# A change to a kernel

A Trainium2 kernel in raw Bass. Each change is traced through the code before it is run; then its result is given, and at the end why.

## The inputs

From the reference program:

~~~python
D_MODEL = 1024
BATCH = 1
SEQ = 512
DEPTH = 2
EPS = 1e-6
ROPE_THETA = 10000.0
NEG = -1e30
TINY = 1e-30
Q_BLOCK = 128
NSA_HEADS = 8
NSA_KV_GROUPS = 2
NSA_HEAD_DIM = 64
CMP_BLOCK = 32
CMP_STRIDE = 16
CMP_HIDDEN = 4 * NSA_HEAD_DIM
SLC_BLOCK = 64
SLC_TOPK = 16
N_LOCAL_FORCED = 2
FORCE_BONUS = 1e4
SLC_Q_BLOCK = 64
WINDOW = 512
MLA_HEADS = 8
MLA_Q_LORA = 256
MLA_KV_LORA = 128
MLA_NOPE = 64
MLA_ROPE = 32
MLA_V = 64
D_FF = 4 * D_MODEL
NSA_Q_COLS = NSA_HEADS * NSA_HEAD_DIM
NSA_KV_COLS = 2 * NSA_KV_GROUPS * NSA_HEAD_DIM
NSA_GATE_COLS = 3 * NSA_HEADS
IN_SPLITS = (NSA_Q_COLS, NSA_KV_COLS, NSA_KV_COLS, NSA_KV_COLS, NSA_GATE_COLS,
             MLA_Q_LORA, MLA_KV_LORA, MLA_ROPE, D_MODEL, D_MODEL)
IN_COLS = sum(IN_SPLITS)
kernel_name = 'hybrid_nsa_mla_gated_block'
_gather_bg = jax.vmap(jax.vmap(lambda t, i: t[i]))
_drawn_inputs = setup_inputs
def setup_inputs(seed: int = 0) -> dict:
    key = jax.random.key(seed)
    ks = jax.random.split(key, 20)
    L = DEPTH
    hd = NSA_HEAD_DIM
    def nrm(k, shape, scale):
        return jax.random.normal(k, shape, jnp.float32) * scale
    def gain(k, shape):
        return 1.0 + nrm(k, shape, 0.02)
    return {
        'x': nrm(ks[0], (BATCH, SEQ, D_MODEL), 1.0),
        'attn_norm': gain(ks[1], (L, D_MODEL)),
        'w_in': nrm(ks[2], (L, D_MODEL, IN_COLS), D_MODEL ** -0.5),
        'cmp_pe': nrm(ks[3], (L, 2, CMP_BLOCK, hd), 0.1),
        'cmp_w1': nrm(ks[4], (L, 2, CMP_BLOCK * hd, CMP_HIDDEN), (CMP_BLOCK * hd) ** -0.5),
        'cmp_w2': nrm(ks[5], (L, 2, CMP_HIDDEN, hd), CMP_HIDDEN ** -0.5),
        'nsa_w_o': nrm(ks[6], (L, NSA_Q_COLS, D_MODEL), NSA_Q_COLS ** -0.5),
        'mla_q_norm': gain(ks[7], (L, MLA_Q_LORA)),
        'mla_kv_norm': gain(ks[8], (L, MLA_KV_LORA)),
        'mla_w_uq': nrm(ks[9], (L, MLA_Q_LORA, MLA_HEADS * (MLA_NOPE + MLA_ROPE)), MLA_Q_LORA ** -0.5),
        'mla_w_ukv': nrm(ks[10], (L, MLA_KV_LORA, MLA_HEADS * (MLA_NOPE + MLA_V)), MLA_KV_LORA ** -0.5),
        'mla_w_o': nrm(ks[11], (L, MLA_HEADS * MLA_V, D_MODEL), (MLA_HEADS * MLA_V) ** -0.5),
        'w_out': nrm(ks[12], (L, D_MODEL, D_MODEL), D_MODEL ** -0.5),
        'mlp_norm': gain(ks[13], (L, D_MODEL)),
        'w_up': nrm(ks[14], (L, D_MODEL, D_FF), D_MODEL ** -0.5),
        'w_down': nrm(ks[15], (L, D_FF, D_MODEL), D_FF ** -0.5),
        'final_norm': gain(ks[16], (D_MODEL,)),
    }
def setup_inputs(seed=0):
    import zlib
    import numpy as np
    out = dict(_drawn_inputs(seed))
    spreads = {}
    factors = {'attn_norm': 8.0,
     'cmp_pe': 2.711,
     'mla_q_norm': 8.0,
     'mla_kv_norm': 8.0,
     'final_norm': 2.846}
    for name, (base, spread) in spreads.items():
        noise = np.random.default_rng([zlib.crc32(name.encode()), seed]).standard_normal(out[name].shape)
        drawn = base * np.exp(spread * noise) if base else spread * noise
        out[name] = jnp.asarray(drawn.astype(out[name].dtype))
    for name, factor in factors.items():
        out[name] = (out[name] * factor).astype(out[name].dtype)
    return out
~~~

## The kernel

This version passes the check below. Parts that the changes do not touch are left out, as marked.

~~~python
from contextlib import ExitStack
import concourse.bass as bass
from concourse import mybir
F32 = mybir.dt.float32
R32 = mybir.dt.float32r
BF16 = mybir.dt.bfloat16
ACT = mybir.ActivationFunctionType
ALU = mybir.AluOpType
AX = mybir.AxisListType
P = 128
L = 2
S = 512
D = 1024
KT = D // P
QT = S // P
HD = 64
HEADS = 8
PAIRS = HEADS // 2
N_CMP = (S - 32) // 16 + 1
NC = 32
# ... lines 21 to 32 left out
UNIT = {item: u for u, item in enumerate(UNITS)}
# ... lines 34 to 42 left out
SN = {u: n for n, u in enumerate(SMALL)}
BN = {u: b for b, u in enumerate(BIG)}
NS, NB = len(SMALL), len(BIG)
# ... lines 46 to 55 left out
JOBS = NSA_JOBS + MLA_JOBS
# ... lines 57 to 59 left out
PT_STEP = 384
PT_LEN = 3 * PT_STEP + S
LAG_SUM, LAG_T, LAG_SPLIT, LAG_PV, LAG_O = 2, 4, 5, 7, 8
# ... lines 63 to 74 left out
for item, steps in ((("MLA", 1), (65, 66, 67, 71)), (("MLA", 2), (73, 74, 75, 78)), (("WA", 0), (76, 77, 79, 80)),
                    (("MLA", 3), (81, 82, 83, 86)), (("WA", 1), (84, 85, 87, 88)), (("WA", 2), (90, 91, 93, 94)),
                    (("WA", 3), (96, 97, 98, 99))):
    for piece, i in enumerate(steps):
# ... lines 79 to 141 left out
class Chain:
    def __init__(self, eng, sem):
        self.eng, self.sem, self.n = eng, sem, 0
    def restart(self):
        self.eng.sem_clear(self.sem)
        self.n = 0
    def mark(self, ins):
        ins.then_inc(self.sem, 1)
        self.n += 1
    def wait(self):
        self.eng.wait_ge(self.sem, self.n)
def build(nc, units, units_n, params, x_in, tables, cf32, cmasks, gates_dram, out):
    ctx = ExitStack()
    with ctx:
# ... lines 156 to 159 left out
        def sem(name):
            return ctx.enter_context(nc.semaphore(name))
# ... lines 162 to 170 left out
        with nc.sbuf_tensor("narrow", [P, 2, 2, 1024], R32) as narrow:
# ... lines 172 to 176 left out
        F = sb("F", [P, 8, S], F32)
# ... lines 178 to 195 left out
        QS = area[:, 0:4096].rearrange("p (h n) -> p h n", h=HEADS)
        KN = area[:, 4096:8192].rearrange("p (g b c n) -> p b g c n", b=2, g=2, c=2)
        VN = area[:, 8192:10240].rearrange("p (t b g n) -> p t b g n", t=QT, b=2, g=2)
# ... lines 199 to 206 left out
        kcmp = area_b[:, S + PT_STEP:S + PT_STEP + 4 * NC].rearrange("p (c n) -> p c n", c=2)
        HV = area_b[:, 4352:5376].rearrange("p (c j g n) -> p c j g n", c=2, j=2, g=2)
        ident, mask01 = constf[:, 0, :], constf[:, 1, :].rearrange("p (q n) -> p q n", q=QT)
        identb, causal = constb[:, 0, :], constb[:, 1, :]
# ... lines 211 to 214 left out
        SB = [bank("S0"), bank("S1")]
        TP = [bank("T0"), bank("T1")]
        O = [bank("O0"), bank("O1")]
        PS = G + TP + O
        def sems(*names):
            return [sem(n) for n in names]
        eps = small[:, 0, 16:17]
        hid_a, hid_b = F[0:64, 6, 0:256], F[0:64, 6, 256:512]
        maskrow = F[:, 7, :]
# ... lines 224 to 226 left out
        turned = SB[0:1] + TP + G + O + SB[1:2]
        final = [F[:, 4, :], F[:, 5, :], F[:, 6, :], F[:, 7, :], F[:, 0, :], F[:, 1, :], Y[:, 0, :], Y[:, 1, :]]
# ... lines 229 to 241 left out
            else:
                eng.wait_ge(s_whi, l * NB + f * U_QUARTER + (BN[u] + 1))
        def split_done(eng, l, u, f=0):
            if u in SN:
                eng.wait_ge(s_wlon[SN[u] % 2], l * (NS // 2) + (SN[u] // 2 + 1))
            else:
# ... lines 248 to 253 stand in the diff
            return (SB + TP)[m % 4]
        def pt_view(slot, c, qt):
            if qt < 3:
                t = PT[:, slot, c, 0:QT * PT_STEP].rearrange("p (k n) -> p k n", n=PT_STEP)
                return t[:, 0:qt + 1, qt * P:(qt + 1) * P]
            t = PT[:, slot, c, P:P + QT * PT_STEP].rearrange("p (k n) -> p k n", n=PT_STEP)
            return t[:, 0:QT, 2 * P:3 * P]
        def tp_view(i, qt):
            return TP[i][:, 0:(qt + 1) * P].rearrange("p (k n) -> p k n", n=P)
        def closes(j):
            t, e, br, qt = JOBS[j]
            if qt > 0 or (j < NSA_NJ and br == 0):
                return None
            return (0 if j < NSA_NJ else HEADS) + 2 * t + e
        def score_tile(j):
            return SB[j % 2][:, 0:(JOBS[j][3] + 1) * P]
# ... lines 270 to 272 left out
        late_gate = [E[:, 2, :], E[:, 3, :], F[:, 1, :], F[:, 2, :], F[:, 3, :], F[:, 0, :]]
        def late_gate_here(eng, l, m):
            eng.wait_ge(s_gld[m % 6], l * (32 if m % 6 < 2 else 16) + 16 * (m // 6 + 1))
        def prob(j, w):
            return F[:, PROB_ROWS[j % len(PROB_ROWS)], 0:w]
        s_const, s_init = sems("s_const", "s_init")
        s_params = sem("s_params")
# ... lines 280 to 286 left out
        s_wused = sem("s_wused")
        s_first = sem("s_first")
        s_gfree = sem("s_gfree")
        s_par = sem("s_par")
        s_sq, s_sqadd = sems("s_sq", "s_sqadd")
        s_eps, s_masks, s_maskrow = sems("s_eps", "s_masks", "s_maskrow")
        s_mstand = sem("s_mstand")
        s_ms, s_rms, s_rec, s_diag, s_spread, s_rs = sems("s_ms", "s_rms", "s_rec", "s_diag", "s_spread", "s_rs")
        s_tab = sem("s_tab")
        s_xhi, s_xlo = sems("s_xhi", "s_xlo")
        s_cosd, s_rot, s_roped = sems("s_cosd", "s_rot", "s_roped")
        s_rhi, s_rlo, s_kl = sems("s_rhi", "s_rlo", "s_kl")
        s_vhi, s_vlo = sems("s_vhi", "s_vlo")
# ... lines 300 to 302 left out
        s_csq, s_cms, s_crms, s_cdiag, s_cspread = sems("s_csq", "s_cms", "s_crms", "s_cdiag", "s_cspread")
        s_csum = sem("s_csum")
        s_cf, s_chi, s_clo = sems("s_cf", "s_chi", "s_clo")
        s_ty = sem("s_ty")
        s_gst = sems("s_gst0", "s_gst1")
        s_ald = sems("s_ald0", "s_ald1")
        s_gld = sems("s_gld0", "s_gld1", "s_gld2", "s_gld3", "s_gld4", "s_gld5")
# ... lines 310 to 315 stand in the diff
        s_trans, s_phi, s_plo = sems("s_trans", "s_phi", "s_plo")
        s_pv = sem("s_pv")
        s_ohi, s_ofree, s_olo = sems("s_ohi", "s_ofree", "s_olo")
        s_mready, s_mhi, s_mlo = sems("s_mready", "s_mhi", "s_mlo")
        s_mab, s_mg, s_mghi, s_mglo = sems("s_mab", "s_mg", "s_mghi", "s_mglo")
        s_hsq, s_hhi, s_hlo = sems("s_hsq", "s_hhi", "s_hlo")
        s_xs, s_turned, s_fina, s_find = sems("s_xs", "s_turned", "s_fina", "s_find")
        s_out, s_outp = sems("s_out", "s_outp")
        s_stand = sem("s_stand")
        s_carry = sem("s_carry")
        s_dvec = sem("s_dvec")
# ... lines 327 to 368 left out
        def _(pool):
# ... lines 370 to 373 left out
            pool.dma_start(F[:, 4, 0:3 * P].rearrange("p (c n) -> p c n", c=3), cmasks).then_inc(s_const, 16)
            pool.dma_start(rope[:, :, :], tables).then_inc(s_const, 16)
            pool.wait_ge(s_const, 48)
            for l in range(L):
                def key_rest(br):
                    pool.wait_ge(s_rhi, l * 6 + (br + 1))
                    for gr in range(2):
                        src = F[64 * gr:64 * gr + 64, 4 + (br + 1) % 2, :]
# ... lines 382 to 384 left out
                    ins.then_inc(s_kl, 1)
                def scale(j):
                    pool.wait_ge(s_rsum, l * (NJ // 2) + (j // 2 + 1))
                    pool.sem_inc(s_stand, 1)
                    t, e, br, qt = JOBS[j]
# ... lines 390 to 400 left out
                def output_rest(n, scaled):
                    half_ = slice(64 * (n % 2), 64 * (n % 2) + 64)
# ... lines 403 to 444 left out
                pool.wait_ge(s_kl, l * 2 + 2)
                pool.wait_ge(s_csq, l * 3 + 2)
                pool.tensor_tensor(csq[:, 0, :], csq[:, 0, :], csq[:, 1, :], ALU.add).then_inc(s_csum, 1)
# ... lines 448 to 496 left out
        def _(act):
            def split_hi(l, u, f=0):
                split_begins(act, l, u, f)
                act.activation(wslot(u)[:, 0, :], staged(u), ACT.Copy).then_inc(s_whin if u in SN else s_whi, 1)
            def row_square(n, m):
                if m >= 3:
                    act.wait_ge(s_sqadd, n * KT + (m - 1))
                act.activation(F[:, m % 2 if m > 0 else 2, :], x[:, m, :], ACT.Square).then_inc(s_sq, 1)
            def row_hi(m, gain):
                act.activation(xg[:, 0, m, :], x[:, m, :], ACT.Copy, scale=gain).then_inc(s_xhi, 1)
# ... lines 507 to 510 left out
            def root(n):
                act.wait_ge(s_ms, n + 1)
                act.activation(rc[:, 1, :], SB[1][:, 0:QT], ACT.Sqrt, scale=1.0 / D, bias=eps).then_inc(s_rms, 1)
            def spread(n):
                act.wait_ge(s_spread, n + 1)
                act.activation(rs[:, :], SB[0][:, :], ACT.Copy).then_inc(s_rs, 1)
# ... lines 517 to 521 left out
            for m in range(KT):
                act.wait_ge(s_x[m if m < 2 else m // 2 + 1], 16)
                row_hi(m, par_all[:, PR_ATTN + m:PR_ATTN + m + 1])
                if m == 0:
                    act.wait_ge(s_wfirst, 16)
                    act.activation(wslot(0)[:, 0, 0:512], staged(0)[:, 0:512], ACT.Copy).then_inc(s_hifirst, 1)
                if m == 1:
                    act.wait_ge(s_w[0], 16)
                    act.activation(wslot(0)[:, 0, 512:1024], staged(0)[:, 512:1024], ACT.Copy).then_inc(s_whi, 1)
# ... lines 531 to 535 left out
            for l in range(L):
                def emptied(t):
                    act.wait_ge(s_gfree, l * NG + (TILE[t] + 1 + GFREE0))
# ... lines 539 to 546 left out
                def q_hi(t):
# ... lines 548 to 550 left out
                    act.activation(QS[64:128, 2 * t + 1, :], q[64:128], ACT.Copy, scale=NSA_SCALE).then_inc(s_rhi, 1)
# ... lines 552 to 558 left out
                def v_hi():
                    act.wait_ge(s_rs, l * 2 + 1)
                    act.wait_ge(s_wused, l * NU + (UNIT["V", 1] + 1 + WUSED0))
                    for tt in range(QT):
                        src = SB[tt // 2][:, 256 * (tt % 2):256 * (tt % 2) + 256].rearrange("p (a n) -> p a n", n=HD)
                        dst = VN[:, tt, :, :, 0:HD].rearrange("p b g n -> p (b g) n")
                        ins = act.activation(dst, src, ACT.Copy, scale=rc[:, 0, tt:tt + 1])
                    ins.then_inc(s_vhi, 1)
                def copies(kind):
                    if kind == 0:
                        act.wait_ge(s_roped, l * 7 + 1)
                        src = F[:, 4, :]
                    else:
                        emptied(("VC", 0))
                        act.wait_ge(s_tb, l * 2 + 1)
                        src = E[:, 0, :]
                    for gr in range(2):
                        act.activation(E[0:64, 1 + gr, :], src[64 * gr:64 * gr + 64, :], ACT.Copy)
                        ins = act.activation(E[64:128, 1 + gr, 0:S - 1], src[64 * gr:64 * gr + 64, 1:S], ACT.Copy)
                    ins.then_inc(s_cc, 1)
                def blocks_hi(kind):
                    act.wait_ge(s_tb, l * 2 + (kind + 1))
                    act.activation(TB[:, kind, :, 0, :], tbf.rearrange("p (j n) -> p j n", j=16), ACT.Copy)\
                        .then_inc(s_tbhi, 1)
                def nsa_gates():
                    act.wait_ge(s_tgT, l + 1)
                    act.activation(gt[:, :, :], g_tile(("GT", 0))[:, 0:QT * 24].rearrange("p (q n) -> p q n", q=QT),
                                   ACT.Tanh, scale=0.5).then_inc(s_tg, 1)
                def swap_key():
                    act.wait_ge(s_pe1, l + 1)
                    act.activation(F[64:96, 6, :], kpe[96:128, :], ACT.Copy)
                    act.activation(F[96:128, 6, :], kpe[64:96, :], ACT.Copy).then_inc(s_swap, 1)
                def c_square(c):
                    emptied(("CQ", c))
                    act.activation(csq[:, c, :], E[:, c, :], ACT.Square).then_inc(s_csq, 1)
                def c_root():
                    act.wait_ge(s_cms, l + 1)
                    for kind in range(2):
                        ins = act.activation(crc[:, 1, kind, :], g_tile(("CM", 0))[:, QT * kind:QT * kind + QT], ACT.Sqrt,
                                             scale=1.0 / (128 if kind else 256), bias=eps)
                    ins.then_inc(s_crms, 1)
                def c_hi(c):
                    act.wait_ge(s_cf, l * 3 + (c + 1))
                    act.activation(cn[:, 0, c, :], E[:, c, :], ACT.Copy).then_inc(s_chi, 1)
                def hidden_copy(kind):
                    act.wait_ge(s_wused, l * NU + (UNIT["W1", 4 * kind + 3] + 1 + WUSED0))
                    act.activation(hid_a, O[kind][64:128, 0:256], ACT.Copy).then_inc(s_hcp, 1)
# ... lines 606 to 608 left out
                def hidden_hi(kind):
                    act.wait_ge(s_hT, l * 2 + (kind + 1))
                    hT = g_tile(("HT", kind))[:, 0:128]
                    if kind == 0:
                        act.activation(HK[:, 0, :, :].rearrange("p j n -> p (j n)"), hT, ACT.Copy, scale=0.5)\
                            .then_inc(s_hThi, 1)
                    else:
                        dst = HV[:, 0, :, :, :].rearrange("p j g (r n) -> p (j g) r n", n=NC)
                        src = hT.rearrange("p (a n) -> p a n", n=NC).unsqueeze(2).broadcast_to([P, 4, 4, NC])
                        act.activation(dst, src, ACT.Copy, scale=0.5).then_inc(s_hThi, 1)
                def kc_hi():
                    act.wait_ge(s_wused, l * NU + (UNIT["W2K", 0] + 1 + WUSED0))
                    act.activation(kcmp[:, 0, :], g_tile(("W2K", 0))[:, 0:64], ACT.Copy).then_inc(s_kchi, 1)
                def vc_hi():
                    act.wait_ge(s_wused, l * NU + (UNIT["W2V", 0] + 1 + WUSED0))
                    for b in range(4):
                        rows = slice(32 * b, 32 * b + 32)
# ... lines 626 to 631 stand in the diff
                    act.activation(E[:, 3 + i, :], F[:, 4 + i, :], ACT.Exp).then_inc(s_cexp, 1)
                def compressed_hi(gr):
                    act.wait_ge(s_cT, l * 2 + (gr + 1))
                    act.activation(pcT[:, gr, 0, :], g_tile(("WT", gr))[:, :], ACT.Copy).then_inc(s_cThi, 1)
                def probs_hi(j):
                    hp, qt = j // QT, JOBS[j][3]
                    act.wait_ge(s_trans, l * NJ + (j + 1))
                    if hp >= 2:
                        act.wait_ge(s_pv, l * NHP + (hp - 1))
                    act.activation(pt_view(hp % 2, 0, qt), tp_view(j % 2, qt), ACT.Copy).then_inc(s_phi, 1)
# ... lines 642 to 646 left out
                def output_hi(j, n):
                    half_ = slice(64 * (n % 2), 64 * (n % 2) + 64)
# ... lines 649 to 651 left out
                    if n == 6:
                        act.wait_ge(s_wused, l * NU + (UNIT["GATE", NGATE - 1] + 1 + WUSED0))
                    act.activation(F[half_, 4, :], O[n % 2][64:128, :], ACT.Copy)
                    act.activation(o_place(n, 0), O[n % 2][0:64, :], ACT.Copy).then_inc(s_ohi, 1)
                def gate_tanh(i):
                    emptied(("GATE", i))
# ... lines 658 to 660 left out
                def mla_key_hi(p, e):
                    act.activation(MK[64:128, p, e, 0, :], kpe[64:128, :], ACT.Copy).then_inc(s_mhi, 1)
                def mla_q(p, e):
                    emptied(("MQ", p, e))
                    act.activation(MQ[:, p % 2, e, 0, :], E[:, e, :], ACT.Copy).then_inc(s_mhi, 1)
                def mla_k(p):
                    act.wait_ge(s_mready, l * 12 + (3 * p + 3))
                    for e in range(2):
                        ins = act.activation(MK[0:64, p % 2, e, 0, :], g_tile(("MK", p, 0))[64 * e:64 * e + 64, :], ACT.Copy)
                    ins.then_inc(s_mhi, 1)
                def mla_v(p):
                    act.wait_ge(s_pv, l * NHP + V_AFTER[p])
                    act.wait_ge(s_wused, l * NU + (UNIT["MLA", p] + 1 + WUSED0))
                    src = g_tile(("MV", p, 0))[:, :].rearrange("p (a n) -> p a n", n=HD)
                    act.activation(MV[p % 2][:, :, :, 0:HD].rearrange("p t e n -> p (t e) n"), src, ACT.Copy)\
# ... lines 676 to 685 left out
                for u, item in enumerate(PREFIX):
# ... lines 687 to 690 left out
                    if 0 < u and u in BN and item != ("GATE", FIRST_GATE - 1) and (l, u) != (0, 1):
                        if name == "KW":
                            k_hi(0)
                        if item == ("GATE", 2):
# ... lines 695 to 726 left out
                    if item in ROPED and ROPED.index(item) > 2:
                        swap(ROPED.index(item))
                    if item == ("GATE", 0):
                        hidden_hi(0)
                        split_hi(l, UNIT["W2K", 0])
                        q_hi(3)
# ... lines 733 to 738 stand in the diff
                        split_hi(l, SMALL[n])
                act.wait_ge(s_cspread, l * 2 + 2)
                for i in range(STEPS):
                    if 0 <= i - LAG_SPLIT < NJ:
                        probs_hi(i - LAG_SPLIT)
                    for t in EMPTY_AT[i]:
# ... lines 745 to 761 left out
                    for t in EMPTY_AT[i - 1]:
                        if t[0] == "GATE":
# ... lines 764 to 783 left out
                for m in range(KT):
# ... lines 785 to 787 left out
                    act.activation(H[:, 0, m, :], F[:, 6 + m % 2, :], ACT.Copy).then_inc(s_mghi, 1)
# ... lines 789 to 816 left out
            for b in range(0, KT, 2):
                act.wait_ge(s_turned, b + 1)
                act.activation(final[b], turned[b][:, :], ACT.Copy, scale=rc[:, 0, b % QT:b % QT + 1]).then_inc(s_fina, 1)
        @block.vector
        def _(dve):
            chain = Chain(dve, s_dvec)
# ... lines 823 to 828 left out
            def row_sum(n, m):
                dve.wait_ge(s_sq, n * KT + (m + 1))
                if m > 0:
                    if m > 1:
                        dve.wait_ge(s_sqadd, n * KT + m)
                    dve.tensor_tensor(F[:, 2, :], F[:, 2, :], F[:, m % 2, :], ALU.add).then_inc(s_sqadd, 2 if m == 1 else 1)
            def masks():
                dve.wait_ge(s_const, 48)
                dve.tensor_copy(constb[:, :, :].rearrange("p c n -> p (c n)"), F[:, 4, 0:3 * P]).then_inc(s_masks, 1)
# ... lines 838 to 871 left out
            for l in range(L):
                def evac(tile, unit, dst):
                    dve.wait_ge(s_wused, l * NU + (UNIT[unit] + 1 + WUSED0))
                    dve.tensor_tensor(dst, g_tile(tile)[:, :], rs[:, :], ALU.mult).then_inc(s_gfree, 1)
                def own(item):
                    dve.wait_ge(s_gfree, l * NG + (TILE[item] + 1 + GFREE0))
                def q_lo(t):
# ... lines 879 to 881 left out
                    rest(QS[0:64, 2 * t + 1, :], q[64:128], NSA_SCALE, QS[64:128, 2 * t + 1, :]).then_inc(s_rlo, 1)
                def cosines(r):
# ... lines 884 to 887 left out
                    dve.tensor_tensor(F[:, 2 + r % 2, :], g_tile(ROPED[r])[:, :], cosR, ALU.mult).then_inc(s_cosd, 1)
                def rotated(r):
                    dve.wait_ge(s_rot, l * 7 + (r + 1))
                    dve.tensor_tensor(F[:, r % 2, :], F[:, r % 2, :], sinR, ALU.mult).then_inc(s_gfree, 1)
                    if r == 2:
                        dve.wait_ge(s_cc, l * 2 + 1)
                    if r in (3, 4):
                        dve.wait_ge(s_kl, l * 2 + (r - 2))
                    if r in (5, 6):
                        dve.wait_ge(s_rlo, l * 4 + (r - 4))
                    own(ROPED[r])
                    dve.tensor_tensor(F[:, 4 + r % 2, :], F[:, 2 + r % 2, :], F[:, r % 2, :], ALU.add).then_inc(s_roped, 1)
                def v_lo():
# ... lines 901 to 905 left out
                    ins.then_inc(s_vlo, 1)
                def blocks(kind):
# ... lines 908 to 913 left out
                    for hf in range(2):
                        pe = par[:, PR_PE + 16 * kind + 8 * hf:PR_PE + 16 * kind + 8 * hf + 8]
                        pe = pe.unsqueeze(2).unsqueeze(3).broadcast_to([P, 8, 2, N_CMP])
                        ins = dve.tensor_tensor(tb[:, 8 * hf:8 * hf + 8, :, 0:N_CMP], tok[:, :, :, hf:hf + N_CMP], pe,
                                                ALU.add)
# ... lines 919 to 927 left out
                def key_sum():
                    dve.wait_ge(s_swap, l + 1)
                    dve.tensor_tensor(kpe[64:128, :], kpe[64:128, :], F[64:128, 6, :], ALU.add).then_inc(s_kpe, 1)
                def nsa_gates():
                    dve.wait_ge(s_tg, l + 1)
                    dve.tensor_scalar(gt[:, :, :], gt[:, :, :], 0.5, 0.5, ALU.mult, ALU.add).then_inc(s_gfree, 1)
                def c_diagonals():
                    dve.wait_ge(s_crms, l + 1)
                    chain.mark(dve.reciprocal(crc[:, 0, :, :], crc[:, 1, :, :]))
                    chain.wait()
# ... lines 938 to 943 left out
                def c_norm(c):
                    dve.wait_ge(s_cspread, l * 2 + (c // 2 + 1))
                    gain = par[:, PR_QN + c:PR_QN + c + 1]
                    dve.scalar_tensor_tensor(E[:, c, :], E[:, c, :], gain, g_tile(("CB", c // 2))[:, :],
# ... lines 948 to 954 left out
                def hidden_sum(kind):
                    dve.wait_ge(s_hcp, l * 2 + (kind + 1))
                    dve.tensor_tensor(hid_b, O[kind][0:64, 0:256], hid_a, ALU.add).then_inc(s_hsum, 1)
                def hidden(kind):
                    dve.wait_ge(s_ht, l * 2 + (kind + 1))
                    dve.scalar_tensor_tensor(hid_b, hid_a, 1.0, hid_b, ALU.add, ALU.mult).then_inc(s_hs, 1)
                def hidden_lo(kind):
                    dve.wait_ge(s_hThi, l * 2 + (kind + 1))
                    hT = g_tile(("HT", kind))[:, 0:128]
# ... lines 964 to 966 left out
                    else:
                        hi = HV[:, 0, :, :, :].rearrange("p j g (r n) -> p (j g) r n", n=NC)
                        lo = HV[:, 1, :, :, :].rearrange("p j g (r n) -> p (j g) r n", n=NC)
                        for r in range(4):
                            ins = rest(lo[:, :, r, :], hT.rearrange("p (a n) -> p a n", n=NC), 0.5, hi[:, :, r, :])
                    ins.then_inc(s_gfree, 1)
                def kc_lo():
                    dve.wait_ge(s_kchi, l * 2 + 1)
                    dve.tensor_tensor(kcmp[:, 1, :], g_tile(("W2K", 0))[:, 0:64], kcmp[:, 0, :], ALU.subtract)\
                        .then_inc(s_gfree, 1)
                def vc_lo():
                    dve.wait_ge(s_kchi, l * 2 + 2)
                    for b in range(4):
                        rows = slice(32 * b, 32 * b + 32)
                        src = g_tile(("W2V", 0))[rows, 0:2 * HD].rearrange("p (g n) -> p g n", g=2)
                        ins = dve.tensor_tensor(vblk[rows, :, b, HD:P], src, vblk[rows, :, b, 0:HD], ALU.subtract)
# ... lines 983 to 993 stand in the diff
                    dve.sem_inc(s_gfree, 1)
                def compressed_weights(i, part):
                    e4 = E[:, 3 + i, :].rearrange("p (q h n) -> p q h n", q=2, h=HEADS)
                    e3 = E[:, 3 + i, :].rearrange("p (a n) -> p a n", n=NC)
                    m4 = mask01[:, 2 * i:2 * i + 2, :].unsqueeze(2).broadcast_to([P, 2, HEADS, NC])
                    tot = small[:, 2 + i, 0:16]
                    if part == 0:
                        dve.wait_ge(s_cexp, l * 2 + (i + 1))
                        chain.mark(dve.tensor_tensor(e4, e4, m4, ALU.mult))
                    elif part == 1:
                        chain.wait()
                        chain.mark(dve.tensor_reduce(tot, e3, AX.X, ALU.add))
                        chain.wait()
                        chain.mark(dve.tensor_scalar(tot, tot, TINY, None, ALU.max))
                        chain.wait()
                        chain.mark(dve.reciprocal(tot, tot))
                    else:
                        chain.wait()
                        own(("GT", 0))
                        chain.mark(dve.tensor_tensor(tot.rearrange("p (q h) -> p q h", q=2),
                                                     tot.rearrange("p (q h) -> p q h", q=2),
                                                     gt[:, 2 * i:2 * i + 2, 0:HEADS], ALU.mult))
                        chain.wait()
                        dve.tensor_tensor(e3, e3, tot.unsqueeze(2).broadcast_to([P, 16, NC]), ALU.mult).then_inc(s_cw, 1)
                def compressed_lo(gr):
                    dve.wait_ge(s_cThi, l * 2 + (gr + 1))
                    dve.tensor_tensor(pcT[:, gr, 1, :], g_tile(("WT", gr))[:, :], pcT[:, gr, 0, :], ALU.subtract)\
                        .then_inc(s_gfree, 1)
                def max_of(i):
# ... lines 1023 to 1025 left out
                    dve.tensor_tensor_reduce(prob(i, w), score_tile(i), maskrow[:, S - w:S], -1.0, 1e38, ALU.add, ALU.min,
# ... lines 1027 to 1030 left out
                def probs_lo(j):
                    slot, qt = (j // QT) % 2, JOBS[j][3]
                    dve.wait_ge(s_phi, l * NJ + (j + 1))
                    dve.tensor_tensor(pt_view(slot, 1, qt), tp_view(j % 2, qt), pt_view(slot, 0, qt), ALU.subtract)\
                        .then_inc(s_plo, 1)
                def output_lo(n):
                    half_ = slice(64 * (n % 2), 64 * (n % 2) + 64)
                    dve.wait_ge(s_ohi, l * NHEAD + (n + 1))
                    dve.tensor_tensor(F[half_, 5, :], O[n % 2][0:64, :], o_place(n, 0), ALU.subtract)\
                        .then_inc(s_ofree, 1)
                    if n == NHEAD - 1:
                        dve.wait_ge(s_ofree, l * NHEAD + NHEAD)
                        dve.wait_ge(s_olo, l * NHEAD + (NHEAD - 1))
                        dve.tensor_tensor(o_place(n, 1), F[half_, 5, :], F[half_, 4, :], ALU.add).then_inc(s_olo, 1)
                def mla_rotate(p, e):
# ... lines 1046 to 1048 left out
                    dve.tensor_tensor(E[:, e, :], g_tile(("MQ", p, e))[:, :], tabM, ALU.mult).then_inc(s_gfree, 1)
                def gated_half(m):
# ... lines 1051 to 1057 left out
                    if m == 4:
                        own(("GATE", NGATE - 1))
# ... lines 1060 to 1076 left out
                def merged_lo(m):
                    dve.wait_ge(s_mghi, l * KT + (m + 1))
                    dve.tensor_tensor(H[:, 1, m, :], F[:, 6 + m % 2, :], H[:, 0, m, :], ALU.subtract).then_inc(s_mglo, 1)
# ... lines 1080 to 1206 left out
                for m in range(KT):
# ... lines 1208 to 1220 left out
                    dve.tensor_tensor(F[:, 6 + m % 2, :], F[:, 4 + m % 2, :], half_out[m], ALU.add).then_inc(s_mg, 1)
# ... lines 1222 to 1228 left out
                def up(f):
                    for m in range(KT):
# ... lines 1231 to 1241 left out
                        dve.tensor_tensor(H[:, 1, m, :], F[:, m % 2, :], H[:, 0, m, :], ALU.subtract).then_inc(s_hlo, 1)
                def down(f, k, splits=True):
                    dve.wait_ge(s_wused, l * NU + f * U_QUARTER + (U_MLP + KT + k + 1 + WUSED0))
                    dve.tensor_tensor(x[:, k, :], x[:, k, :], last_tile(k)[:, :], ALU.add).then_inc(s_gfree, 1)
# ... lines 1246 to 1272 left out
        def _(pe):
# ... lines 1274 to 1292 left out
            def spread(n):
                pe.wait_ge(s_diag, n + 1)
                pe.matmul(SB[0][:, :], ones[:, :], F[:, 3, :], start=True, stop=True).then_inc(s_spread, 1)
            pe.sem_inc(s_wused, WUSED0)
            for l in range(L):
# ... lines 1298 to 1301 left out
                def emptied(t):
                    pe.wait_ge(s_gfree, l * NG + (TILE[t] + 1 + GFREE0))
                def project(item, first=None):
                    unit(UNIT[item])
                    free(item)
                    tile(g_tile(item)[:, :], UNIT[item], xg, first)
                def values_of(hf):
                    u = UNIT["V", hf]
                    unit(u)
                    for tt in range(QT):
                        dst = SB[tt // 2][:, 256 * (tt % 2):256 * (tt % 2) + 256]
                        for k in range(4):
                            a, b = rows(xg, 4 * hf + k), wtile(u, k, 256)
                            cols = slice(tt * P, (tt + 1) * P)
                            pe.matmul(dst, a(0)[:, cols], b(0), start=hf == 0 and k == 0 and tt % 2 == 0, stop=False,
                                      skip_group_check=True)
                            pe.matmul(dst, a(0)[:, cols], b(1), start=False, stop=False, skip_group_check=True)
                            ins = pe.matmul(dst, a(1)[:, cols], b(0), start=False, stop=hf == 1 and k == 3,
                                            skip_group_check=True)
                    ins.then_inc(s_wused, 1)
                def gates_T():
# ... lines 1323 to 1325 left out
                    for tt in range(QT):
                        ins = pe.transpose(g_tile(("GT", 0))[:, 24 * tt:24 * tt + 24], E[0:24, 5, tt * P:(tt + 1) * P],
                                           ident[0:24, 0:24])
                    ins.then_inc(s_tgT, 1)
                def hidden(i):
# ... lines 1331 to 1334 left out
                    for c in range(4):
                        j = 4 * (i % 4) + c
                        for b in range(2):
                            ins = pe.matmul(O[kind][:, 0:256], TB[:, kind, j, :, :].rearrange("p c n -> p (c n)"), wtile(u, c, 256)(b),
                                            start=j == 0 and b == 0, stop=j == 15 and b == 1)
                    ins.then_inc(s_wused, 1)
                def hidden_T(kind):
                    free(("HT", kind))
                    pe.wait_ge(s_hs, l * 2 + (kind + 1))
                    pe.sem_inc(s_carry, 1)
                    for c in range(2):
                        ins = pe.transpose(g_tile(("HT", kind))[:, 64 * c:64 * c + 64],
                                           hid_b[:, P * c:P * c + P], ident[0:64, 0:64])
                    ins.then_inc(s_hT, 1)
                def compressed_keys():
                    unit(UNIT["W2K", 0])
                    free(("W2K", 0))
                    emptied(("HT", 0))
                    for c in range(2):
                        ins = three(g_tile(("W2K", 0))[:, 0:64], wtile(UNIT["W2K", 0], c), lambda b: HK[:, b, c, :],
                                    c == 0, c == 1)
                    ins.then_inc(s_wused, 1)
                def compressed_values():
                    unit(UNIT["W2V", 0])
                    free(("W2V", 0))
                    emptied(("HT", 1))
                    for gr in range(2):
                        for c in range(2):
                            ins = three(g_tile(("W2V", 0))[:, 64 * gr:64 * gr + 64], lambda b: HV[:, b, c, gr, :],
# ... lines 1364 to 1385 stand in the diff
                    free(("WT", gr))
                    pe.wait_ge(s_cw, l * 2 + 2)
                    for qt in range(QT):
                        cols = (qt % 2) * 256 + gr * P
                        ins = pe.transpose(g_tile(("WT", gr))[:, qt * P:(qt + 1) * P], E[:, 3 + qt // 2, cols:cols + P],
                                           ident)
                    ins.then_inc(s_cT, 1)
                def c_mean_squares():
# ... lines 1394 to 1396 left out
                    for kind, tiles in enumerate(((0,), (2,))):
                        for tt in range(QT):
                            for c in tiles:
                                ins = pe.matmul(g_tile(("CM", 0))[:, QT * kind + tt:QT * kind + tt + 1],
# ... lines 1401 to 1403 left out
                def c_spread(kind):
                    free(("CB", kind))
                    pe.wait_ge(s_cdiag, l + 1)
                    pe.matmul(g_tile(("CB", kind))[:, :], ones[:, :], csq[:, kind, :], start=True, stop=True)\
                        .then_inc(s_cspread, 1)
                def gate(i, piece):
                    u, dst = UNIT["GATE", i], g_tile(("GATE", i))[:, :]
                    if piece == 0:
                        unit(u)
                        free(("GATE", i))
                    for k in (2 * piece, 2 * piece + 1):
                        ins = three(dst, wtile(u, k), rows(xg, k), k == 0, k == KT - 1)
                    if piece == PIECES - 1:
                        ins.then_inc(s_wused, 1)
                def mla(p, piece):
                    u = UNIT["MLA", p]
                    if piece == 0:
                        pe.wait_ge(s_clo, l * 3 + 3)
                        unit(u)
                    free(tile_of(("MLA", p), piece))
                    dst = g_tile(tile_of(("MLA", p), piece))
                    if piece < 2:
                        for k in range(2):
                            ins = three(dst[:, :], wtile(u, 2 * k + piece), rows(cn, k), k == 0, k == 1)
                        ins.then_inc(s_mready, 1)
                    elif piece == 2:
                        three(dst[:, :], wtile(u, 4), rows(cn, 2), True, True).then_inc(s_mready, 1)
                    else:
                        for tt in range(QT):
                            ins = three(dst[:, tt * P:(tt + 1) * P], lambda c: cn[:, c, 2, tt * P:(tt + 1) * P],
                                        wtile(u, 5), True, True)
                        ins.then_inc(s_wused, 1)
                def gate_ahead(i):
                    project(("GATE", i), (lambda k: compressed_scores(i - 3, k)) if i in (3, 4) else None)
# ... lines 1438 to 1482 left out
                def products(i):
                    t, e, br, qt = JOBS[i]
                    w = (qt + 1) * P
                    dst = score_tile(i)
# ... lines 1487 to 1490 left out
                    else:
                        a, b = lambda c: MQ[:, t % 2, e, c, qt * P:w], lambda c: MK[:, t % 2, e, c, 0:w]
                        pe.matmul(dst, a(0), b(0), start=True, stop=False, skip_group_check=True)
                        pe.matmul(dst, a(0), b(1), start=False, stop=False, skip_group_check=True)
                        ins = pe.matmul(dst, a(1), b(0), start=False, stop=True, skip_group_check=True)
                    return ins
                def scores(i):
                    t, e, br, qt = JOBS[i]
                    if i >= 2:
                        pe.wait_ge(s_max, l * NJ + (i - 1))
                    if i >= NSA_NJ and qt == QT - 1:
                        pe.wait_ge(s_mlo, l * NMLO + (max(MLO["MQ", t, e], MLO["PE", min(t, 1), e]) + 1))
                        emptied(("MK", t, 0))
# ... lines 1504 to 1513 left out
                def values(j):
# ... lines 1515 to 1517 left out
                    dst = O[n % 2]
                    opens = kt == QT - 1 and br == 0
                    pe.wait_ge(s_plo, l * NJ + (j + 1))
                    if opens and n == 1:
                        emptied(("WT", 1))
                    if opens and n >= 2:
                        pe.wait_ge(s_ofree, l * NHEAD + (n - 1))
                    if opens and not nsa and e == 0:
                        emptied(("MV", t, 0))
                    if nsa and br == 1 and kt == 0:
                        gr, b = t // 2, 2 * (t % 2) + e
                        emptied(("WT", gr))
                        for c in range(2):
                            pe.matmul(dst[:, :], vblk[:, gr, b, :], pcT[:, gr, c, :], start=False, stop=False,
                                      skip_group_check=True)
                    v = VN[:, kt, br, t // 2, :] if nsa else MV[t % 2][:, kt, e, :]
                    for c in range(2):
                        ins = pe.matmul(dst[:, kt * P:S], v, PT[:, slot, c, kt * S:(kt + 1) * S - kt * P],
                                        start=opens and c == 0, stop=closes(j) is not None and c == 1,
                                        skip_group_check=True)
                    if kt == 0:
                        ins.then_inc(s_pv, 1)
                def nsa_half(i, piece):
                    u, m = UNIT["WA", i], 2 * i + piece // 2
                    if piece == 0:
                        unit(u)
                        pe.wait_ge(s_olo, l * NHEAD + HEADS)
                    if piece % 2 == 0:
                        free(("A", m))
                    for k in (2 * (piece % 2), 2 * (piece % 2) + 1):
                        ins = three(g_tile(("A", m))[:, :], wtile(u, 4 * (m % 2) + k), rows(on if k < 3 else xg, k),
                                    k == 0, k == 3)
                    if piece % 2 == 1:
                        ins.then_inc(s_first if m % 2 == 0 else s_wused, 1)
                def between(item, piece):
                    name, i = item
                    if name == "GATE":
                        gate(i, piece)
                    elif name == "MLA":
                        mla(i, piece)
                    elif name == "WA":
                        nsa_half(i, piece)
                    else:
                        weights_T(i)
# ... lines 1562 to 1567 stand in the diff
                    if i == 0:
# ... lines 1569 to 1574 stand in the diff
                        values(i - LAG_PV)
                    if 0 <= i - LAG_T < NJ:
                        turn(i - LAG_T)
                def mla_half(m, ks):
                    for k in ks:
                        ins = three(b_tile(m)[:, :], wtile(U_WB + m // 2, 4 * (m % 2) + k), rows(xg, 4 + k), k == 0, k == 3)
                    if k == 3:
# ... lines 1582 to 1660 left out
            last_squares(F[:, 1, :], False).then_inc(s_ms, 1)
# ... lines 1662 to 1675 left out
def _units(w):
# ... lines 1677 to 1680 left out
    for l in range(L):
        wi, w1, w2 = w["w_in"][l], w["cmp_w1"][l], w["cmp_w2"][l]
        def put(u, slab):
            dst = narrow[l * NS + SN[u]] if u in SN else slabs[l * NB + BN[u]]
# ... lines 1685 to 1762 left out
    ins = {k: nc.dram_tensor(k, v.shape, mb.dt.from_np(v.dtype), kind="ExternalInput").ap() for k, v in arrays.items()}
# ... lines 1764 to 1769 left out
~~~

## The check

Each version is built for the chip and then run in the instruction-level simulator with its race detector on. The run must end, and the outputs must be finite and agree with the reference within bounds. A version can fail by a data race, a semaphore race, a deadlock, NaN or inf, wrong values, a read of memory that it has not written, or a refusal by the build. The simulator fills memory that was never written with NaN and refuses most reads of bytes that still belong to an earlier tile.

## Change 1, to the kernel above

~~~diff
--- before.py
+++ after.py
@@ -248,6 +248,8 @@
                 eng.wait_ge(s_wlo[BN[u] % 2], l * (NB // 2) + f * KT + (BN[u] // 2 + 1))
         def g_tile(t):
             return PS[BANK[t]]
+        def score_bank(i, q2):
+            return (SB[0] if i == 0 else O[0]) if q2 else g_tile(("CS", i))
         def last_tile(n):
             return PS[LAST_BANKS[n % 4]]
         def b_tile(m):
@@ -310,6 +312,7 @@
         s_hcp, s_hsum, s_ht, s_hs = sems("s_hcp", "s_hsum", "s_ht", "s_hs")
         s_hT, s_hThi = sems("s_hT", "s_hThi")
         s_kchi = sem("s_kchi")
+        s_ccp = sem("s_ccp")
         s_cs, s_cmax, s_cexp, s_cw = sems("s_cs", "s_cmax", "s_cexp", "s_cw")
         s_cT, s_cThi = sems("s_cT", "s_cThi")
         s_scores, s_max, s_exp, s_rsum, s_scl = sems("s_scores", "s_max", "s_exp", "s_rsum", "s_scl")
@@ -626,6 +629,15 @@
                         src = g_tile(("W2V", 0))[rows, 0:2 * HD].rearrange("p (g n) -> p g n", g=2)
                         ins = act.activation(vblk[rows, :, b, 0:HD], src, ACT.Copy)
                     ins.then_inc(s_kchi, 1)
+                def compressed_copy(i):
+                    act.wait_ge(s_cs, l * 2 + (i + 1))
+                    act.wait_ge(s_kl, l * 2 + 2)
+                    act.wait_ge(s_rlo, l * 4 + 4)
+                    for q2 in range(2):
+                        parts = score_bank(i, q2)[:, :].rearrange("p (h c n) -> p h c n", c=2, n=NC)
+                        ins = act.activation(F[:, 4 + i, 256 * q2:256 * q2 + 256].rearrange("p (h n) -> p h n", n=NC),
+                                             parts[:, :, 1, :], ACT.Copy)
+                    ins.then_inc(s_ccp, 1)
                 def compressed_exp(i):
                     act.wait_ge(s_kpe, l + 1)
                     act.wait_ge(s_cmax, l * 2 + (i + 1))
@@ -733,6 +745,8 @@
                     if item == ("W1", 7):
                         hidden_copy(1)
                         hidden_tanh(1)
+                    if item in (("GATE", 3), ("GATE", 4)):
+                        compressed_copy(i - 3)
                     if name == "GATE":
                         gate_tanh(i)
                     for n in SMALL_AT.get(item, []):
@@ -983,11 +997,18 @@
                     ins.then_inc(s_gfree, 1)
                 def compressed_max(i):
                     dve.wait_ge(s_cs, l * 2 + (i + 1))
-                    sc = g_tile(("CS", i))[:, :].rearrange("p (a n) -> p a n", n=NC)
+                    dve.wait_ge(s_kl, l * 2 + 2)
+                    dve.wait_ge(s_ccp, l * 2 + (i + 1))
+                    for q2 in range(2):
+                        parts = score_bank(i, q2)[:, :].rearrange("p (h c n) -> p h c n", c=2, n=NC)
+                        half_ = F[:, 4 + i, 256 * q2:256 * q2 + 256].rearrange("p (h n) -> p h n", n=NC)
+                        ins = dve.tensor_tensor(half_, half_, parts[:, :, 0, :], ALU.add)
+                    chain.mark(ins)
+                    chain.wait()
+                    sc = F[:, 4 + i, :].rearrange("p (a n) -> p a n", n=NC)
                     chain.mark(dve.tensor_reduce(small[:, i, 0:16], sc, AX.X, ALU.max, negate=True))
                     chain.wait()
-                    dve.wait_ge(s_kl, l * 2 + 2)
-                    ins = dve.tensor_tensor(F[:, 4 + i, :].rearrange("p (a n) -> p a n", n=NC), sc,
+                    ins = dve.tensor_tensor(sc, sc,
                                             small[:, i, 0:16].unsqueeze(2).broadcast_to([P, 16, NC]), ALU.add)
                     ins.then_inc(s_cmax, 1)
                     dve.wait_ge(s_cmax, l * 2 + (i + 1))
@@ -1364,22 +1385,25 @@
                                         wtile(UNIT["W2V", 0], c, 64), c == 0, c == 1)
                     ins.then_inc(s_wused, 1)
                 def compressed_scores(i, piece):
-                    dst, q2 = g_tile(("CS", i)), piece // 4
-                    qt = 2 * i + q2
+                    q2 = piece // 4
+                    dst, qt = score_bank(i, q2), 2 * i + q2
                     if piece == 0:
                         free(("CS", i))
                         emptied(("W2K", 0))
                         pe.wait_ge(s_masks, 1)
                         pe.wait_ge(s_rlo, l * 4 + 4)
+                    if piece == 4 and i == 0:
+                        pe.wait_ge(s_vlo, l + 1)
+                    if piece == 4 and i == 1:
+                        pe.wait_ge(s_hs, l * 2 + 1)
                     for h in (2 * (piece % 4), 2 * (piece % 4) + 1):
-                        for c in range(2):
-                            pe.matmul(dst[:, q2 * 256 + h * NC:q2 * 256 + (h + 1) * NC],
-                                      QS[:, h, qt * P:(qt + 1) * P], kcmp[:, c, (h // 4) * NC:(h // 4 + 1) * NC],
-                                      start=(piece == 0 and h == 0 and c == 0), stop=False, skip_group_check=True)
+                        pe.matmul(dst[:, 2 * h * NC:2 * (h + 1) * NC], QS[:, h, qt * P:(qt + 1) * P],
+                                  kcmp[:, :, (h // 4) * NC:(h // 4 + 1) * NC],
+                                  start=(piece % 4 == 0 and h == 0), stop=False, skip_group_check=True)
                     if piece % 4 == 3:
-                        ins = pe.matmul(dst[:, q2 * 256:(q2 + 1) * 256], identb,
+                        ins = pe.matmul(dst[:, :].rearrange("p (h c n) -> p h c n", c=2, n=NC)[:, :, 0, :], identb,
                                         cmask[:, qt, :].unsqueeze(1).broadcast_to([P, HEADS, NC]),
-                                        start=False, stop=(q2 == 1), skip_group_check=True)
+                                        start=False, stop=True, skip_group_check=True)
                     if piece == 7:
                         ins.then_inc(s_cs, 1)
                 def weights_T(gr):
@@ -1562,6 +1586,7 @@
                 pe.wait_ge(s_vlo, l + 1)
                 pe.wait_ge(s_kl, l * 2 + 2)
                 pe.wait_ge(s_rlo, l * 4 + 4)
+                pe.wait_ge(s_cmax, l * 2 + 1)
                 for i in range(STEPS):
                     if i < NJ:
                         scores(i)
@@ -1569,6 +1594,8 @@
                         hidden_T(1)
                     if i == 2:
                         compressed_values()
+                    if i == LAG_PV:
+                        pe.wait_ge(s_cmax, l * 2 + 2)
                     for piece in FILL[i]:
                         between(*piece)
                     if 0 <= i - LAG_PV < NJ:
~~~

### Trace

1. The diff, in order.
 - `score_bank(i, q2)`: the CS tile for q2=0; `SB[0]` (i=0) or `O[0]` (i=1) for q2=1.
 - `s_ccp`: one new semaphore.
 - ACT `compressed_copy(i)`: reads the `c=1` columns of both banks, writes `F[:, 4+i, :]`, increments `s_ccp`.
 - ACT prefix: calls it at items ("GATE",3) and ("GATE",4), before `gate_tanh`.
 - DVE `compressed_max`: waits `s_kl` and `s_ccp`, adds the `c=0` columns into F, then reduces and subtracts in F.
 - PE `compressed_scores`: one matmul per head, 64 columns wide; a strided mask matmul; waits on `s_vlo` and `s_hs` at piece 4.
 - PE loop: `s_cmax >= l*2+1` before it and `l*2+2` at `i == LAG_PV` (7).

2. Shapes. Head h writes `dst[:, 64h:64h+64]`; h=0 gives 0:64, h=3 gives 192:256, h=7 gives 448:512. Thus 512 fp32 fill exactly one 2 KiB bank. The moving operand `kcmp[:, :, 0:32]` or `[:, :, 32:64]` is [128,2,32], 64 columns in order c, n. The view `(h c n)` with c=2, n=32 matches: c=0 at 64h..64h+31, c=1 at 64h+32..64h+63. The mask output is [128,8,32] with stride 64 between heads, 256 columns matching the broadcast cmask. A stepped fp32 output in PSUM is legal; the Trainium skill's PSUM page calls non-contiguous patterns slow, not wrong.

3. Accumulation flags. Does the new start clear something still needed? `start` holds at piece 0 h=0 (CS bank) and piece 4 h=0 (other bank). Under the skill's PSUM page, start clears bits of the whole bank on the written quadrants, and matmuls without it overwrite clear columns and add on set ones. In each bank heads 0..7 write disjoint columns: head 0 overwrites, heads 1..7 find clear bits and overwrite, and the mask finds bits set and adds. The mask goes only into c=0, hence once into the final sum. Values equal the old hi+lo+mask with a different addition place.

4. `SB[0]` before its new use. The printed writer is `values_of`, tt 0 and 1, read by ACT `v_hi` and DVE `v_lo`. `v_hi` increments `s_vhi`; `v_lo` increments `s_vlo`, and its opening waits are left out. PE now waits `s_vlo >= l+1` before piece 4 of i=0, the same value as the old wait before the loop. `spread` also used `SB[0]`; its reader increments `s_rs`, on which `v_hi` waits, so it precedes V. Could the wait come before V is projected, a hang? The PREFIX order is left out; the printed lines neither show V after GATE 3 nor before it.

5. `SB[0]` after. The next PE write is `scores(0)`, since `score_tile(0)` is `SB[0]`. Before the loop PE waits `s_cmax >= l*2+1`. That increment is on the DVE subtraction after its reads of `SB[0]`, and DVE itself waited `s_ccp >= l*2+1`, so ACT's read is covered too. For l=0 the value is 1, for l=1 it is 3; two increments per layer, one from each i in DVE order. The value cannot be met by a different instruction than intended.

6. `O[0]` before its new use. `hidden` kind 0 accumulates `O[0][:, 0:256]`; ACT `hidden_copy(0)` reads rows 64:128 and increments `s_hcp`; DVE `hidden_sum(0)` waits on that and reads rows 0:64; then `hidden(0)` increments `s_hs`. PE waits `s_hs >= l*2+1`, which follows both reads. Kind 1 uses `O[1]`. Can it hang? ACT's `hidden_hi(0)` at item ("GATE",0) already needs `s_hT`, which needs `s_hs` of kind 0, so that value is reached before GATE 4 on any advancing ACT queue.

7. `O[0]` after. `values(0)` runs at i=7 and opens `O[0]` with start. The wait `s_cmax >= l*2+2` precedes the `between` calls of that step. Before it, PE has issued scores 0..7, whose `s_max` need is at most `l*NJ+6`, so DVE can progress through the early maxima. A tile in FILL sitting in `O[0]` before i=7 is a question, because `PS` includes O; BANK is left out. The printed `emptied(("WT", 1))` at n == 1 points to `O[1]` for WT 1, and `weights_T` waits `s_cw >= l*2+2`, which follows both maxima anyway. Other BANK entries cannot be checked.

8. `F[:, 4+i]`. Who holds those rows when ACT writes? `rotated` puts r=3,5 in F5 and r=4,6 in F4, read by `q_hi` and `q_lo`; Pool `key_rest` reads r=1 and r=2 from the same rows. ACT waits `s_kl >= l*2+2` (Pool done) and `s_rlo >= l*4+4` (all four q_lo). `q_lo(3)` is the last, so rows 4 and 5 are both released. The ACT reader of F4 in `copies(0)` is earlier on the same queue, and DVE waits `s_cc` before r=2 overwrites F4. Layer 1 uses 4 and 8, matching the counts per layer.

9. The ACT to DVE hand-over. ACT issues two copies, the increment on the second; ACT is strict FIFO by the skill's TensorE page. DVE waits `s_ccp`, then adds: one input SBUF, one PSUM, fp32 output SBUF, shapes [128,8,32] all three. Only one tensor input comes from PSUM, as required. `chain.mark` is on the second add and `chain.wait` precedes the reduce; the reduce is marked and waited before its scalar is read. Both halves, columns 0:256 and 256:512, are written before the reduce reads 512.

10. Bank conflicts. ACT reads only after `s_cs`, placed on the last matmul of piece 7, and PE finishes in order. DVE reads the banks only after ACT's copies of the same i. While DVE handles i=0 (`SB[0]`, CS 0), PE may be on i=1 (`O[0]`, CS 1); `free(("CS", i))` still guards the CS bank, and `s_gfree` is incremented after DVE's `s_cmax` wait.

11. Deadlock across queues. At GATE 3 ACT waits `s_cs`, whose PE chain needs `s_masks`, `s_rlo` (q_hi(3) was issued at GATE 0), W2K emptied and V. None needs ACT's `gate_tanh(3)`. DVE then waits `s_ccp`, which ACT gives without needing `s_cmax`. PE's pre-loop wait needs `compressed_max(0)`; its DVE call site is left out, and a place after `max_of(0)` would hang, but nothing printed shows that.

12. Weighing. Each new bank and row has a printed release before and a printed wait after; arithmetic and flags hold. The riskiest access is `scores(0)` into `SB[0]`, closed by `pe.wait_ge(s_cmax, l * 2 + 1)`. The residue is hidden order of PREFIX, BANK and the DVE call sites, where a hang or a conflict could lie. The forecast is a pass.

Verdict before the run: it passes the check (chance of passing: 80 in 100).

### Result

The version passed the check.

## Why change 1 passed

A near version failed with a data race:

~~~text
PsumBankConflict: PSUM bank conflict (core 0): PE WRITE(S0) and the earlier Activation READ(S0) both use PSUM bank 2, partitions 0-31, and nothing orders them: the earlier instruction is Activation instruction #126 and engine PE is only synchronized with Activation instructions through #123.
Prior Instruction I-1925 : ACT Activation out=[dt.float32@F_set+2304:[[4096, 128], [1, 256]]] in=[dt.float32@S0_set+32:[[512, 128], [64, 8], [1, 32]], 0, 1, 0] func=ActivationFunctionType.Copy  update:S[s_ccp]++1
[cut]
~~~

From that version to this one:

~~~diff
--- before.py
+++ after.py
@@ -1587,5 +1587,5 @@
                 pe.wait_ge(s_kl, l * 2 + 2)
                 pe.wait_ge(s_rlo, l * 4 + 4)
-                emptied(("CS", 0))
+                pe.wait_ge(s_cmax, l * 2 + 1)
                 for i in range(STEPS):
                     if i < NJ:
@@ -1596,5 +1596,5 @@
                         compressed_values()
                     if i == LAG_PV:
-                        emptied(("CS", 1))
+                        pe.wait_ge(s_cmax, l * 2 + 2)
                     for piece in FILL[i]:
                         between(*piece)
~~~

The easiest place to break is PE's first reuse of `SB[0]`. ACT's `compressed_copy(0)` and DVE's `compressed_max(0)` read `score_bank(0, 1)`, which is `SB[0]`, and `scores(0)` then writes `SB[0]`. In this version `pe.wait_ge(s_cmax, l * 2 + 1)` stands before the loop. That increment sits on the DVE subtraction. Before it DVE waited `s_ccp >= l * 2 + 1`, read the bank and waited on its chain, so one wait covers ACT's reads and DVE's.

The near version had `emptied(("CS", 0))` there, a wait on `s_gfree`. Its message names PE WRITE(S0) against ACT's read at `S0_set+32` into `F_set+2304`. Since 2304 = 4*512 + 256, that is the q2=1 copy of `compressed_copy(0)`, instruction #126, while PE was synchronized with ACT only through #123. So the count on `s_gfree` did not carry ACT's read to PE. The reason is not printed. The bare `dve.sem_inc(s_gfree, 1)` in `compressed_max` stands behind `dve.wait_ge(s_cmax, l * 2 + (i + 1))`, so that line alone does not explain it; the position of CS 0 in the count (`TILE`, `GFREE0`) is left out.

The rule is the message's and the PSUM page's: two engines on one bank and quadrant must be ordered. `O[0]` has the same shape, guarded by the `l * 2 + 2` wait; no run shows that one failing alone.

On a chip. No chip run of this version is shown, and a pass in the simulator leaves that open.

The trace in hindsight. The forecast was right. Step 5 decided it: it named `scores(0)` as the next writer of `SB[0]` and tied the `s_cmax` increment to DVE's reads and, through `s_ccp`, to ACT's. The pass settles the open doubts of steps 4, 7 and 11, as far as the simulator goes: neither the `s_vlo` wait nor the pre-loop `s_cmax` wait hangs, and no tile in `O[0]` conflicts before `LAG_PV`. Those steps rested on left-out lines: the PREFIX order, BANK and the DVE call site of `compressed_max`.

To carry over. When a change borrows a PSUM bank that another engine reads, check that the next writer's wait can be met only once all those reads are complete; a general tile-free count serves only if its value cannot be reached earlier.
